# A change to a kernel

A Trainium2 kernel in raw Bass. Each change is traced through the code before it is run; then its result is given, and at the end why.

## The inputs

From the reference program:

~~~python
D_MODEL = 1024
BATCH = 1
SEQ = 256
DEPTH = 1
DEC_BATCH = 8
DEC_SEQ = 4
PAST_LEN = 256
PAGE_SIZE = 128
HEAD_DIM = 64
H_A = 8
HKV_A = 1
G_A = H_A // HKV_A
H_IDX = 8
D_IDX = 64
TOPK_A_MAX = 256
H_B = 8
HKV_B = 2
G_B = H_B // HKV_B
MOBA_BLOCK = 256
TOPK_B = 3
D_FF = 2752
ROPE_THETA = 10000.0
EPS = 1e-6
Q_BLOCK = 128
W_QA = H_A * HEAD_DIM
W_KA = HKV_A * HEAD_DIM
W_VA = HKV_A * HEAD_DIM
W_QI = H_IDX * D_IDX
W_KI = D_IDX
W_WI = H_IDX
W_QB = H_B * HEAD_DIM
W_KB = HKV_B * HEAD_DIM
W_VB = HKV_B * HEAD_DIM
N_IN = W_QA + W_KA + W_VA + W_QI + W_KI + W_WI + W_QB + W_KB + W_VB + 2 * D_MODEL
kernel_name = "hybrid_dsa_moba_macaron_step"
_drawn_inputs = setup_inputs
def setup_inputs(seed: int = 0) -> dict:
    key = jax.random.key(seed)
    ks = jax.random.split(key, 32)
    n_pages = PAST_LEN // PAGE_SIZE
    n_used = DEC_BATCH * n_pages
    n_pool = n_used + n_used // 4
    def nrm(k, shape, scale=1.0):
        return jax.random.normal(k, shape, jnp.float32) * scale
    def gain(k, shape):
        return 1.0 + 0.01 * jax.random.normal(k, shape, jnp.float32)
    page_table = jax.random.permutation(ks[7], n_pool)[:n_used].reshape(DEC_BATCH, n_pages).astype(jnp.int32)
    return {
        "x_prompt": nrm(ks[0], (BATCH, SEQ, D_MODEL)),
        "x_sample": nrm(ks[1], (DEC_BATCH, DEC_SEQ, D_MODEL)),
        "cache_k_a": nrm(ks[2], (DEPTH, n_pool, PAGE_SIZE, HKV_A, HEAD_DIM)),
        "cache_v_a": nrm(ks[3], (DEPTH, n_pool, PAGE_SIZE, HKV_A, HEAD_DIM)),
        "cache_kidx_a": nrm(ks[4], (DEPTH, n_pool, PAGE_SIZE, D_IDX)),
        "cache_k_b": nrm(ks[5], (DEPTH, n_pool, PAGE_SIZE, HKV_B, HEAD_DIM)),
        "cache_v_b": nrm(ks[6], (DEPTH, n_pool, PAGE_SIZE, HKV_B, HEAD_DIM)),
        "page_table": page_table,
        "ffn1_norm": gain(ks[8], (DEPTH, D_MODEL)),
        "ffn1_w_in": nrm(ks[9], (DEPTH, D_MODEL, 2 * D_FF), D_MODEL ** -0.5),
        "ffn1_w_out": nrm(ks[10], (DEPTH, D_FF, D_MODEL), D_FF ** -0.5),
        "mix_norm": gain(ks[11], (DEPTH, D_MODEL)),
        "w_in": nrm(ks[12], (DEPTH, D_MODEL, N_IN), D_MODEL ** -0.5),
        "q_norm_a": gain(ks[13], (DEPTH, HEAD_DIM)),
        "k_norm_a": gain(ks[14], (DEPTH, HEAD_DIM)),
        "q_norm_b": gain(ks[15], (DEPTH, HEAD_DIM)),
        "k_norm_b": gain(ks[16], (DEPTH, HEAD_DIM)),
        "gate_bias": nrm(ks[17], (DEPTH, 2 * D_MODEL), 0.01),
        "w_up_a": nrm(ks[18], (DEPTH, H_A * HEAD_DIM, D_MODEL), (H_A * HEAD_DIM) ** -0.5),
        "w_up_b": nrm(ks[19], (DEPTH, H_B * HEAD_DIM, D_MODEL), (H_B * HEAD_DIM) ** -0.5),
        "w_out": nrm(ks[20], (DEPTH, D_MODEL, D_MODEL), D_MODEL ** -0.5),
        "ffn2_norm": gain(ks[21], (DEPTH, D_MODEL)),
        "ffn2_w_in": nrm(ks[22], (DEPTH, D_MODEL, 2 * D_FF), D_MODEL ** -0.5),
        "ffn2_w_out": nrm(ks[23], (DEPTH, D_FF, D_MODEL), D_FF ** -0.5),
    }
def setup_inputs(seed=0):
    import zlib
    import numpy as np
    out = dict(_drawn_inputs(seed))
    spreads = {}
    factors = {'ffn1_norm': 7.722,
     'mix_norm': 4.898,
     'q_norm_a': 52.953,
     'k_norm_a': 32.371,
     'q_norm_b': 56.998,
     'k_norm_b': 22.032,
     'gate_bias': 64.0,
     'ffn2_norm': 42.088}
    for name, (base, spread) in spreads.items():
        noise = np.random.default_rng([zlib.crc32(name.encode()), seed]).standard_normal(out[name].shape)
        drawn = base * np.exp(spread * noise) if base else spread * noise
        out[name] = __import__('jax').numpy.asarray(drawn.astype(out[name].dtype))
    for name, factor in factors.items():
        out[name] = (out[name] * factor).astype(out[name].dtype)
    return out
~~~

## The kernel

This version passes the check below. Parts that the changes do not touch are left out, as marked.

~~~python
from contextlib import ExitStack
import numpy as np
import concourse.bass as bass
from concourse import mybir
F32 = mybir.dt.float32
F32R = mybir.dt.float32r
BF16 = mybir.dt.bfloat16
I32 = mybir.dt.int32
ALU = mybir.AluOpType
ACT = mybir.ActivationFunctionType
AX = mybir.AxisListType.X
P = 128
EPS = 1e-6
ROPE_THETA = 10000.0
NEG = -float(2.0 ** 100)
TAKEN = -3.0e38
TAKEN_LIMIT = -2.0e38
NP_TOK, N_SEQ, N_NEW = 256, 8, 4
NS_TOK = N_SEQ * N_NEW
N = NP_TOK + NS_TOK
PAST = 256
PAGE = 128
NPG = PAST // PAGE
HD = 64
HEADS = 8
TOPK_PROMPT = NP_TOK // 4
TOPK_SAMPLE = (PAST + N_NEW) // 4
NK_S = PAST + NS_TOK
D = 1024
KB = D // P
DFF = 2752
FB = -(-DFF // P)
FTAIL = DFF - (FB - 1) * P
NR, NU = 6, 4
AHEAD = NU
C_ID, C_SWAP, C_BLK, C_ONE = 0, P, 2 * P, 3 * P
C_COS, C_SIN = 4 * P, 4 * P + N
C_CAUSAL = C_SIN + N
C_MASKS = C_CAUSAL + 2 * P
C_EXP = C_MASKS + NK_S
C_EXPT = C_EXP + 2 * P
C_HSEL = C_EXPT + 2 * NS_TOK
C_ALL = C_HSEL + HEADS
def shape_constants():
    c = np.zeros((P, C_ALL), np.float32)
    half = HD // 2
    inv = (np.float32(ROPE_THETA) ** (-np.arange(half, dtype=np.float32) / np.float32(half))).astype(np.float32)
    pos = np.concatenate([np.arange(NP_TOK), np.tile(PAST + np.arange(N_NEW), N_SEQ)]).astype(np.float32)
    ang = (pos[None, :] * inv[:, None]).astype(np.float32)
    c[:, C_COS:C_COS + N] = np.tile(np.cos(ang), (4, 1))
    c[:, C_SIN:C_SIN + N] = np.tile(np.concatenate([-np.sin(ang), np.sin(ang)]), (2, 1))
    p = np.arange(P)
    c[p ^ half, C_SWAP + p] = 1.0
    c[p, C_ID + p] = 1.0
    c[:, C_BLK:C_BLK + P] = (p[:, None] // HD == p[None, :] // HD) / HD
    c[:, C_ONE:C_ONE + P] = 1.0 / D
    keys = np.arange(2 * P)
    c[:, C_CAUSAL:C_CAUSAL + 2 * P] = np.where(keys[None, :] <= P + p[:, None], 0.0, NEG)
    b, t = np.arange(NS_TOK) // N_NEW, np.arange(NS_TOK) % N_NEW
# ... lines 60 to 69 left out
    units, first = [], {}
# ... lines 71 to 101 left out
    def project(*cols):
        units.append((KB, sum(w for w, _ in cols), [(0, P, 0, KB, sum(w for w, _ in cols[:i]), w, "w_in", 0, at)
                                                    for i, (w, at) in enumerate(cols)]))
# ... lines 105 to 126 left out
def packed_weights(weights):
    units, _ = weight_plan()
    out = np.zeros((len(units), P, KB, P), np.float32)
    for v, (_, _, pieces) in enumerate(units):
        for p0, np_, k0, nk, c0, w, name, r0, s0 in pieces:
            piece = weights[name][r0:r0 + nk * np_, s0:s0 + w].reshape(nk, np_, w)
            out[v, p0:p0 + np_, k0:k0 + nk, c0:c0 + w] = piece.transpose(1, 0, 2)
    return out
U_QI, U_KA, U_KI, U_KB, U_VB, U_VW, U_QB, U_QA, U_GATE, U_END = 0, 4, 5, 6, 7, 8, 9, 13, 17, 33
NORMED = [U_KA, U_KB] + list(range(U_QB, U_QA + 4))
LAST_QUERY = {U_KB: 0, U_QB + 3: 1, U_QA + 3: 2}
ROTATED = [u for u in range(U_GATE) if u not in (U_VB, U_VW)]
GAIN_OF = {U_KA: 41, U_KB: 43} | {u: 42 for u in range(U_QB, U_QB + 4)} | {u: 40 for u in range(U_QA, U_QA + 4)}
GAIN_ROWS = 44
T_VB, T_VA, T_WI, T_ALL = 0, 2 * HD, 3 * HD, 3 * HD + HEADS
X_PARTS = ((0, 2), (2, 4), (4, KB))
WARM = 16
Y_PARTS = ((0, 4), (4, 6), (6, 7), (7, KB))
IDX, MOBA, DSA = 0, 1, 2
N_STEPS = 24
STEPS_OF_SLOT = {12 + i: [2 * i, 2 * i + 1] for i in range(4)} | {17 + 2 * i: [8 + 2 * i, 9 + 2 * i] for i in range(8)}
TOK_SLOT, SCORE_SLOT = 11, 16
ROT_DELAY = 3
SEARCH_SLOT, SEARCH_STEPS = 20, 3
def step_kind(m):
    kind, a = divmod(m, 8)
    return (kind, 1, a) if a < 4 else (kind, 0, a - 4) if a < 6 else (kind, 2, a - 6)
def step_heads(form, i):
    return (i % 2, [i - i % 2, i - i % 2 + 1], 2 * P) if form == 1 else (i, [0, 1, 2, 3], P)
def out_group(m):
    kind, form, i = step_kind(m)
    g = (kind - 1) * 3 + {1: 0, 0: 1, 2: 2}[form]
    return g, i == {1: 3, 0: 1, 2: 1}[form]
def build(nc, a, o):
    units, first = weight_plan()
    ctx = ExitStack()
    with ctx:
        sems = {}
        def sem(name):
            sems[name] = ctx.enter_context(nc.semaphore(name))
            return sems[name]
        here = [-(-nc.sbuf_base // 128) * 128]
        def sb(name, shape, dt=F32, at=None):
            size = int(np.prod(shape[1:])) * (2 if dt == BF16 else 4)
            where = here[0] if at is None else at
            t = nc.alloc_sbuf_tensor_at(name, shape, dt, offset=where)
            if at is None:
                here[0] += -(-size // 32) * 32
            return t, where
        def new(name, shape, dt=F32):
            return sb(name, shape, dt)[0]
# ... lines 178 to 185 left out
        warm, _ = sb("warm", [P, 512], BF16, at=at_hlo)
        blk = lambda i: at_h + i * N * 4
        sq, _ = sb("sq", [P, KB, N], at=blk(0))
        qi, _ = sb("qi", [P, 4, N], at=blk(0))
        qb, _ = sb("qb", [P, 4, N], at=blk(4))
        qa, _ = sb("qa", [P, 4, N], at=blk(8))
        bhi, _ = sb("bhi", [P, 4, N], F32R, at=blk(0))
        blo, _ = sb("blo", [P, 4, N], F32R, at=blk(12))
        ahi, _ = sb("ahi", [P, 4, N], F32R, at=blk(4))
        alo, _ = sb("alo", [P, 4, N], F32R, at=blk(16))
        gates, _ = sb("gates", [P, 16, N], at=blk(20))
        kv, _ = sb("kv", [P, 5, N], at=blk(36))
        roots, _ = sb("roots", [P, 2, N], at=blk(41))
        masksb, _ = sb("masksb", [NS_TOK, NK_S], BF16, at=blk(43))
        expb, _ = sb("expb", [NS_TOK, 2 * P], BF16, at=blk(43) + 2 * NK_S)
        kt, at_kt = sb("kt", [P, 3, N_SEQ, PAST])
        kt_pages = kt[:, :, :, :].rearrange("p c b (j k) -> p c (b j) k", k=PAGE)
        mhi, _ = sb("mhi", [P, KB, N], F32R, at=blk(36))
        mlo, _ = sb("mlo", [P, KB, N], F32R, at=at_kt)
# ... lines 205 to 216 left out
        eps_col = new("eps_col", [P, 16])
        rot_tmp = tmp[:, :, 0, :]
# ... lines 219 to 238 left out
        ps = [ctx.enter_context(nc.psum_tensor(f"ps{i}", [P, 512], F32)) for i in range(8)]
        zloc = ([qi[:, i, :] for i in range(4)] + [kv[:, i, :] for i in range(5)]
                + [qb[:, i, :] for i in range(4)] + [qa[:, i, :] for i in range(4)])
        KT_OF = {IDX: 0, MOBA: 1, DSA: 2}
        Q_OF = {IDX: qi, MOBA: qb, DSA: qa}
        K_OF = {IDX: kv[:, 1, :], MOBA: kv[:, 2, :], DSA: kv[:, 0, :]}
        c_ = lambda at, n, rows_=P: cst[0:rows_, at:at + n]
# ... lines 246 to 250 left out
        (squares_ready, ms_done, root_ready, n_hi, n_lo) = [sem(s) for s in
            "squares_ready ms_done root_ready n_hi n_lo".split()]
        w_hi, w_lo, unit_done = [sem(s) for s in "w_hi w_lo unit_done".split()]
        first_hi, first_lo, x_squared = [sem(s) for s in "first_hi first_lo x_squared".split()]
        (gate_scaled, silu_done, pair_free, prod_ready, h_hi, h_lo, down_evac) = [sem(s) for s in
            "gate_scaled silu_done pair_free prod_ready h_hi h_lo down_evac".split()]
        (z_ready, zsq_ready, zg_ready, zms_done, zroot_ready, zrstd_ready, zn_ready) = [sem(s) for s in
            "z_ready zsq_ready zg_ready zms_done zroot_ready zrstd_ready zn_ready".split()]
        swapped, rot_ready, rot_cos, z_final = [sem(s) for s in "swapped rot_ready rot_cos z_final".split()]
        (tok_T, tok_ready, va2_ready, wi_ready, wexp_ps, wexp_ready) = [sem(s) for s in
            "tok_T tok_ready va2_ready wi_ready wexp_ps wexp_ready".split()]
        qz_zero, qz_ready = [sem(s) for s in "qz_zero qz_ready".split()]
        (logits_done, max_done, soft_done, rinv_ready, probs_ready, probsT_done, probsT_ready) = [sem(s) for s in
            "logits_done max_done soft_done rinv_ready probs_ready probsT_done probsT_ready".split()]
        pv_done, out_hi, out_lo = [sem(s) for s in "pv_done out_hi out_lo".split()]
        idx_acc, score_ps, score_ready, sel_ready = [sem(s) for s in "idx_acc score_ps score_ready sel_ready".split()]
        (up_b_done, sig_ready, a_gated, b_gated, m_scaled, m_hi, m_lo, o_evac) = [sem(s) for s in
            "up_b_done sig_ready a_gated b_gated m_scaled m_hi m_lo o_evac".split()]
        dve_chain, pool_chain = [sem(s) for s in "dve_chain pool_chain".split()]
        LOOP_UNITS, LOOP_PAIRS = 12, 6
        G_LOOPS = FB // 2 // 3
        G_HEAD = 2
        D_LOOPS = D // P // 4
        FIRST_HALF = KB // 2
        PAGE_DMAS = 16 * 7 * N_SEQ * NPG
        MS_AFTER = (2, 1)
        MS_BANK = (7, 0, 7)
        BANKS_FREE = 3
        DOWN_FREE = 3
        UP_A_BANK = (0, 1, 4, 5)
        UP_B_BANK = (7, 6, 2, 3)
        def landed(v):
            return 16 * (v // NR + 1)
        LANDED_A_TURN = 16 * (LOOP_UNITS // NR)
        def x_part(k):
            return next(i for i, (a_, b_) in enumerate(X_PARTS) if a_ <= k < b_)
        def index_among(u, those):
            return those.index(u)
        def sample_columns(ap, kind, s):
            order = "p (b s m t) -> p s m b t" if kind == MOBA else "p (b m s t) -> p s m b t"
            return ap.rearrange(order, b=N_SEQ, m=4, s=2, t=N_NEW)[:, s]
        def z_bank(u):
            return (6, 7, 1, 2)[u] if u < 4 else 6 + u % 2
        def last_of_bank(u):
            return u - 2 if u >= 6 else u - 4
        def out_views(t, bank, kind, form):
            if form < 2:
                return [(t[:, :, form * P:(form + 1) * P], bank[:, :].rearrange("p (m q) -> p m q", m=4))]
            halves = [slice(s * HD, (s + 1) * HD) for s in range(2)]
            return [(t[h, :, NP_TOK:N].rearrange("p m (b t) -> p m b t", t=N_NEW),
                     sample_columns(bank[h, 0:2 * P], kind, s)) for s, h in enumerate(halves)]
        block = ctx.enter_context(nc.Block())
        @block.sync
        def _(sp):
            def load_x(i):
                k0, k1 = X_PARTS[i]
                sp.dma_start(x[:, k0:k1, :], a["x"][:, k0:k1, :]).then_inc(x_in[i], 16)
            def load(v, it=None):
                at = 0 if it is None else LOOP_UNITS * it
                if v >= NR:
                    sp.wait_ge(w_hi, v - NR + 1 + at)
                    sp.wait_ge(w_lo, v - NR + 1 + at)
                nk = units[v][0]
                src = a["weights"][v] if it is None else a["weights"][bass.ds(v + at, 1)].rearrange("u p k c -> (u p) k c")
                if v == 0:
                    half = slice(0, FIRST_HALF)
                    sp.dma_start(raw[:, 0, half, :], src[:, half, :]).then_inc(first_in, 16)
                    load_x(0)
                    load_x(1)
                    half = slice(FIRST_HALF, KB)
                    sp.dma_start(raw[:, 0, half, :], src[:, half, :]).then_inc(raw_in[0], 16)
                    load_x(2)
                else:
                    sp.dma_start(raw[:, v % NR, 0:nk, :], src[:, 0:nk, :]).then_inc(raw_in[v % NR], 16)
            for f in (1, 2):
                g0, d0 = first[f"G{f}"], first[f"D{f}"]
                for v in range(g0, g0 + LOOP_UNITS):
                    load(v)
                with sp.Fori(0, G_LOOPS - 1) as it:
                    for v in range(g0 + LOOP_UNITS, g0 + 2 * LOOP_UNITS):
                        load(v, it)
                for v in range(g0 + G_LOOPS * LOOP_UNITS, d0):
                    load(v)
                with sp.Fori(0, D_LOOPS) as it:
                    for v in range(d0, d0 + LOOP_UNITS):
                        load(v, it)
                if f == 1:
                    for v in range(first["P"], first["G2"]):
                        load(v)
            for k0, k1 in Y_PARTS:
                sp.wait_ge(down_evac, DOWN_FREE + KB + k1)
                sp.dma_start(o["y"][:, k0:k1, :], x[:, k0:k1, :]).then_inc(out_done, 16)
            sp.wait_ge(out_done, 16 * (5 + len(Y_PARTS)))
        @block.gpsimd
        def _(pool):
            pool_ops = [0]
            def squares(r, ready, base):
                n = pool_ops[0]
                for k in range(KB + 1):
                    if k < KB:
                        pool.wait_ge(ready, base + k + 1)
                        if k >= 3:
                            pool.wait_ge(pool_chain, n + 2 * k - 2)
                        dst = sq_block[k % 2] if k else ssq
                        nc.gpsimd.tensor_tensor(dst, x[:, k, :], x[:, k, :], ALU.mult).then_inc(pool_chain, 1)
                    if k >= 2:
                        pool.wait_ge(pool_chain, n + 2 * k - 2)
                        ins = nc.gpsimd.tensor_tensor(ssq, ssq, sq_block[(k - 1) % 2], ALU.add)
                        ins.then_inc(*((pool_chain, 1) if k < KB else (squares_ready, 1)))
                pool_ops[0] += 2 * KB - 2
            for k in range(1, KB):
                pool.wait_ge(x_squared, k + 1)
                if k >= 2:
                    pool.wait_ge(pool_chain, k - 1)
                ins = nc.gpsimd.tensor_tensor(ssq, sq[:, 0, :] if k == 1 else ssq, sq[:, k, :], ALU.add)
                ins.then_inc(*((pool_chain, 1) if k < KB - 1 else (squares_ready, 1)))
            pool_ops[0] = KB - 2
            nc.gpsimd.dma_start(ptab[:], a["page_table"].rearrange("a b -> (a b)")[None, :]).then_inc(ptab_in, 16)
            pool.wait_ge(ptab_in, 16)
            n_pool = a["cache_v_a"].shape[0]
            with pool.Fori(0, N_SEQ * NPG) as i:
# ... lines 372 to 380 left out
            def sample_queries(kind):
                if kind == IDX:
                    nc.gpsimd.memset(qz[:], 0.0).then_inc(qz_zero, 1)
                    pool.wait_ge(qz_zero, 1)
                for s in range(2):
                    half = slice(s * HD, (s + 1) * HD)
                    dst = sample_columns(qz[half, kind, :], kind, s)
                    src = Q_OF[kind][half, :, NP_TOK:N].rearrange("p m (b t) -> p m b t", t=N_NEW)
                    nc.gpsimd.tensor_copy(dst, src).then_inc(qz_ready, 1)
                    pool.wait_ge(qz_ready, 2 * kind + s + 1)
            def weigh(m):
                kind, form, i = step_kind(m)
                nh, w = {1: (2, 2 * P), 0: (4, P), 2: (1, NK_S)}[form]
                pool.wait_ge(rinv_ready, m - 7)
                pool.wait_ge(soft_done, m + 1)
                pv = probs[:, m % 2, 0:nh * w].rearrange("p (h k) -> p h k", h=nh)
                r = rinv[:, 4 * m:4 * m + nh].unsqueeze(2).to_broadcast([P, nh, w])
                nc.gpsimd.tensor_tensor(pv, pv, r, ALU.mult).then_inc(probs_ready, 1)
            for u in range(U_END):
                if u - 1 != NORMED[-1]:
                    for m in STEPS_OF_SLOT.get(u, []):
                        if 8 <= m:
                            weigh(m)
                if u - ROT_DELAY in ROTATED:
                    i = index_among(u - ROT_DELAY, ROTATED)
                    z = zloc[u - ROT_DELAY]
                    pool.wait_ge(swapped, i + 1)
                    nc.gpsimd.tensor_tensor(z, z, c_(C_COS, N), ALU.mult).then_inc(rot_cos, 1)
                    pool.wait_ge(rot_cos, i + 1)
                    pool.wait_ge(rot_ready, i + 1)
                    nc.gpsimd.tensor_tensor(z, z, rot_tmp[:, i % 2, :], ALU.add).then_inc(z_final, 1)
                    if u - ROT_DELAY in LAST_QUERY:
                        pool.wait_ge(z_final, i + 1)
                        sample_queries(LAST_QUERY[u - ROT_DELAY])
                if u - 1 == NORMED[-1]:
                    for m in STEPS_OF_SLOT.get(u, []):
                        weigh(m)
                if u - 1 in NORMED:
                    i = index_among(u - 1, NORMED)
                    pool.wait_ge(zg_ready, i + 1)
                    pool.wait_ge(zrstd_ready, i + 1)
                    nc.gpsimd.tensor_tensor(zloc[u - 1], zloc[u - 1], roots[:, i % 2, :], ALU.mult).then_inc(zn_ready, 1)
                if u == TOK_SLOT:
                    pool.wait_ge(tok_ready, 3)
                    for s in range(2):
                        nc.gpsimd.tensor_copy(va2[:, s * HD:(s + 1) * HD], tok[0:NS_TOK, 2, T_VA:T_WI]).then_inc(va2_ready, 1)
                        pool.wait_ge(va2_ready, s + 1)
            squares(2, o_evac, 0)
        @block.scalar
        def _(act):
            act.dma_start(gains[:], a["gain_cols"]).then_inc(gains_in, 16)
            def split_hi(v, it=0):
                nk, w, _ = units[v]
                act.wait_ge(raw_in[v % NR], landed(v) + LANDED_A_TURN * it)
                if v >= NU:
                    act.wait_ge(unit_done, v - NU + 1 + LOOP_UNITS * it)
                nc.scalar.activation(whi[:, v % NU, 0:nk, 0:w], raw[:, v % NR, 0:nk, 0:w], ACT.Copy)\
                    .then_inc(w_hi, 1)
            def first_split_hi(v, half):
                if v or half:
                    act.wait_ge(raw_in[v], 16)
                else:
                    act.wait_ge(first_in, 16)
                ks = slice(half * FIRST_HALF, (half + 1) * FIRST_HALF)
                nc.scalar.activation(whi[:, v, ks, :], raw[:, v, ks, :], ACT.Copy).then_inc(w_hi if half else first_hi, 1)
            def square(k):
                nc.scalar.activation(sq[:, k, :], x[:, k, :], ACT.Square).then_inc(x_squared, 1)
            preloads = [0]
            act.wait_ge(masks_ready, 1)
            def preload(function):
                c = 5 + preloads[0]
                preloads[0] += 1
                nc.scalar.activation(eps_col[:, c:c + 1], eps_col[:, 0:1], function)
            def root(r):
                act.wait_ge(ms_done, r + 1)
                nc.scalar.activation(rms, ps[MS_BANK[r]][:, 0:N], ACT.Sqrt, bias=eps_col[:, 0:1]).then_inc(root_ready, 1)
            def norm_hi(r, k, it=0):
                if r == 0:
                    act.wait_ge(x_in[x_part(k)], 16)
                elif r == 1:
                    act.wait_ge(down_evac, DOWN_FREE + k + 1 + 4 * it)
                else:
                    act.wait_ge(o_evac, k + 1)
                at = slice(k, k + 1) if isinstance(it, int) else bass.ds(4 * it + k, 1)
                g = slice(KB * r + k, KB * r + k + 1) if isinstance(it, int) else bass.ds(4 * it + KB * r + k, 1)
                nc.scalar.activation(nhi[:, at, :], x[:, at, :], ACT.Copy, scale=gains[:, g]).then_inc(n_hi, 1)
# ... lines 467 to 502 left out
            def gate_up(f):
                for p in range(G_HEAD):
                    pair(f, p)
                with act.Fori(0, G_LOOPS) as it:
                    for p in range(G_HEAD, G_HEAD + LOOP_PAIRS):
                        pair(f, p, it)
                for p in range(G_HEAD + G_LOOPS * LOOP_PAIRS, FB):
                    pair(f, p)
            def down_turn(it):
                v0 = first["D1"]
                for j in range(LOOP_UNITS):
                    if j % 6 >= 4:
                        norm_hi(1, 2 * (j // 6) + j % 6 - 4, it)
                    split_hi(v0 + j + AHEAD, it)
# ... lines 517 to 520 left out
            def evict(m):
                n = m - 8
                act.wait_ge(probsT_done, n + 1)
                if n >= 2:
                    act.wait_ge(pv_done, n - 1)
                if step_kind(m)[1] == 2:
                    nc.scalar.activation(probsT[:, n % 2, 0:256], ps[2 + n % 2][:, 0:256], ACT.Copy)
                    nc.scalar.activation(probsT[0:NS_TOK, n % 2, 256:384], ps[2 + n % 2][0:NS_TOK, 256:384],
                                         ACT.Copy).then_inc(probsT_ready, 1)
                else:
                    nc.scalar.activation(probsT[:, n % 2, :], ps[2 + n % 2][:, :], ACT.Copy).then_inc(probsT_ready, 1)
# ... lines 532 to 552 left out
            def outputs_hi(m):
                if m >= 8 and out_group(m)[1]:
                    g = out_group(m)[0]
                    kind, form, _ = step_kind(m)
                    act.wait_ge(pv_done, m - 8 + 1)
                    dst_t = bhi if kind == MOBA else ahi
                    for dst, src in out_views(dst_t, ps[5 - g % 2], kind, form):
                        ins = nc.scalar.activation(dst, src, ACT.Copy)
                    ins.then_inc(out_hi, 1)
            for u in range(U_END):
# ... lines 563 to 569 left out
                if u == TOK_SLOT:
                    for t in range(3):
                        r = P if t < 2 else NS_TOK
                        act.wait_ge(tok_T, t + 1)
                        nc.scalar.activation(tok[0:r, t, :], ps[(2, 3, 0)[t]][0:r, 0:T_ALL], ACT.Copy).then_inc(tok_ready, 1)
                    act.wait_ge(z_final, index_among(U_KB, ROTATED) + 1)
                    for name, b, w in (("k_a", 0, HD), ("kidx", 1, HD), ("k_b", 2, P), ("v_b", 3, P), ("v_a", 4, HD)):
                        act.dma_start(o[name], kv[0:w, b, :]).then_inc(out_done, 16)
# ... lines 578 to 580 left out
                if u == 0:
                    preload(ACT.Sqrt)
                    root(1)
                if u - 1 in NORMED:
                    i = index_among(u - 1, NORMED)
                    act.wait_ge(zms_done, i + 1)
                    if i >= 2:
                        act.wait_ge(zn_ready, i - 1)
                    nc.scalar.activation(roots[:, i % 2, :], ps[5][:, 0:N], ACT.Sqrt, bias=eps_col[:, 0:1]).then_inc(zroot_ready, 1)
                    if i == len(NORMED) - 1:
                        preload(ACT.Exp)
                if u in NORMED:
                    i = index_among(u, NORMED)
                    z = zloc[u]
                    act.wait_ge(z_ready, u + 1)
                    if i >= 2:
                        act.wait_ge(zms_done, i - 1)
                    nc.scalar.activation(act_tmp[:, i % 2, 0, :], z, ACT.Square).then_inc(zsq_ready, 1)
                    act.wait_ge(zsq_ready, i + 1)
                    nc.scalar.activation(z, z, ACT.Copy, scale=gains[:, GAIN_OF[u]:GAIN_OF[u] + 1]).then_inc(zg_ready, 1)
                if last_root:
                    for m in STEPS_OF_SLOT.get(u, []):
# ... lines 603 to 607 left out
            def gate(j):
                for b in (j, 8 + j):
                    act.wait_ge(z_ready, U_GATE + b + 1)
                    nc.scalar.activation(gates[:, b, :], gates[:, b, :], ACT.Sigmoid,
                                         bias=gains[:, 24 + b:25 + b]).then_inc(sig_ready, 1)
            gate(0)
            outputs_hi(N_STEPS - 1)
# ... lines 615 to 634 left out
        def _(dve):
            chained = [0]
            def link(ins):
                chained[0] += 1
                ins.then_inc(dve_chain, 1)
                dve.wait_ge(dve_chain, chained[0])
            def split_lo(v, it=0):
                nk, w, _ = units[v]
                dve.wait_ge(w_hi, v + 1 + LOOP_UNITS * it)
                nc.vector.tensor_tensor(wlo[:, v % NU, 0:nk, 0:w], raw[:, v % NR, 0:nk, 0:w],
                                        whi[:, v % NU, 0:nk, 0:w].bitcast(F32), ALU.subtract).then_inc(w_lo, 1)
            def first_split_lo(v, half):
                if half:
                    dve.wait_ge(w_hi, v + 1)
                else:
                    dve.wait_ge(first_hi, v + 1)
                ks = slice(half * FIRST_HALF, (half + 1) * FIRST_HALF)
                nc.vector.tensor_tensor(wlo[:, v, ks, :], raw[:, v, ks, :], whi[:, v, ks, :].bitcast(F32),
                                        ALU.subtract).then_inc(w_lo if half else first_lo, 1)
# ... lines 654 to 660 left out
            def norm_lo(r, k, it=0):
                dve.wait_ge(n_hi, KB * r + k + 1 + 4 * it)
                at = slice(k, k + 1) if isinstance(it, int) else bass.ds(4 * it + k, 1)
                g = slice(KB * r + k, KB * r + k + 1) if isinstance(it, int) else bass.ds(4 * it + KB * r + k, 1)
                nc.vector.scalar_tensor_tensor(nlo[:, at, :], x[:, at, :], gains[:, g], nhi[:, at, :].bitcast(F32),
                                               ALU.mult, ALU.subtract).then_inc(n_lo, 1)
            def inverse_rms(r):
                dve.wait_ge(root_ready, r + 1)
                link(nc.vector.reciprocal(rstd[:], rms))
# ... lines 670 to 714 left out
            def gate_up(f):
                for p in range(G_HEAD):
                    pair(f, p)
                with dve.Fori(0, G_LOOPS) as it:
                    for p in range(G_HEAD, G_HEAD + LOOP_PAIRS):
                        pair(f, p, it)
                for p in range(G_HEAD + G_LOOPS * LOOP_PAIRS, FB):
                    pair(f, p)
# ... lines 723 to 748 left out
            def search_step(c):
                for work, rounds, final, mask, last_count in searches:
                    r = work.shape[0]
                    if 0 <= c < rounds:
                        link(nc.vector.max(best[0:r, :], work[:]))
                        if c == rounds - 1 and last_count:
                            link(nc.vector.memset(best[0:r, last_count:8], TAKEN))
                        link(nc.vector.match_replace(work[:], best[0:r, :], work[:], TAKEN))
                    if c == rounds:
                        link(nc.vector.tensor_scalar(work[:], work[:], TAKEN_LIMIT, NEG, ALU.is_gt, ALU.mult))
                        nc.vector.tensor_tensor(final[:], work[:], mask, ALU.add).then_inc(sel_ready, 1)
                    c -= rounds + 1
            def attend(m):
                if 8 <= m < N_STEPS:
                    kind, form, i = step_kind(m)
                    nh, w = {1: (2, 2 * P), 0: (4, P), 2: (1, NK_S)}[form]
                    dve.wait_ge(logits_done, m + 1)
                    nc.vector.tensor_reduce(nmax[:, 4 * m:4 * m + nh], ps[m % 2][:, 0:nh * w].rearrange("p (h k) -> p h k", h=nh),
                                            AX, ALU.max, negate=True).then_inc(max_done, 1)
                if m == 8:
                    dve.wait_ge(score_ps, 2)
                    nc.vector.tensor_tensor(acc_s[:], ps[3][0:NS_TOK, 0:NK_S], c_(C_MASKS, NK_S, NS_TOK), ALU.add)\
                        .then_inc(score_ready, 1)
                    dve.wait_ge(score_ready, 1)
            def attend_late(m):
                if m < 6:
                    kind, form, i = step_kind(m)
                    half, blocks, w = step_heads(form, i)
                    acc = acc1 if form == 1 else acc0
                    mask = c_(C_CAUSAL, 2 * P) if form == 1 else c_(C_CAUSAL + P, P)
                    dve.wait_ge(soft_done, m + 1)
                    for j, b in enumerate(blocks):
                        h = 2 * b + half
                        ins = nc.vector.scalar_tensor_tensor(
                            acc[:], probs[:, m % 2, j * w:(j + 1) * w], wi_p[:, form, h:h + 1],
                            mask if i == 0 and j == 0 else acc[:], ALU.mult, ALU.add)
                        if j == len(blocks) - 1:
                            ins.then_inc(idx_acc, 1)
                            dve.wait_ge(idx_acc, m + 1)
                        else:
                            link(ins)
                if 8 <= m < N_STEPS:
                    nh = {1: 2, 0: 4, 2: 1}[step_kind(m)[1]]
                    dve.wait_ge(soft_done, m + 1)
                    nc.vector.reciprocal(rinv[:, 4 * m:4 * m + nh], rsum[:, 4 * m:4 * m + nh]).then_inc(rinv_ready, 1)
            def outputs_lo(m):
                if m >= 8 and out_group(m)[1]:
                    g = out_group(m)[0]
                    kind, form, _ = step_kind(m)
                    dve.wait_ge(out_hi, g + 1)
                    lo_t, hi_t = (blo, bhi) if kind == MOBA else (alo, ahi)
                    for (dst, src), (hi, _) in zip(out_views(lo_t, ps[5 - g % 2], kind, form),
                                                   out_views(hi_t, ps[5 - g % 2], kind, form)):
                        ins = nc.vector.tensor_tensor(dst, src, hi.bitcast(F32), ALU.subtract)
                    ins.then_inc(out_lo, 1)
            for u in range(U_END):
                for m in STEPS_OF_SLOT.get(u, []):
# ... lines 806 to 818 left out
                if u < U_GATE:
                    w = units[vp + u][1]
                    nc.vector.tensor_tensor(zloc[u][0:w], bank[0:w, 0:N], rstd[0:w, :], ALU.mult).then_inc(z_ready, 1)
                else:
                    nc.vector.tensor_tensor(gates[:, u - U_GATE, :], bank[:, 0:N], rstd[:], ALU.mult).then_inc(z_ready, 1)
                if u:
                    split_lo(vp + u + AHEAD)
                for m in STEPS_OF_SLOT.get(u, []):
                    outputs_lo(m - 2)
                if u - ROT_DELAY in ROTATED:
                    i = index_among(u - ROT_DELAY, ROTATED)
                    dve.wait_ge(swapped, i + 1)
                    if i >= 2:
                        dve.wait_ge(z_final, i - 1)
                    nc.vector.tensor_tensor(rot_tmp[:, i % 2, :], ps[4][:, 0:N], c_(C_SIN, N), ALU.mult).then_inc(rot_ready, 1)
                for m in late:
                    attend_late(m)
                if u - 1 in NORMED:
                    i = index_among(u - 1, NORMED)
                    dve.wait_ge(zroot_ready, i + 1)
                    nc.vector.reciprocal(roots[:, i % 2, :], roots[:, i % 2, :]).then_inc(zrstd_ready, 1)
                if u == TOK_SLOT:
                    dve.wait_ge(tok_ready, 3)
                    nc.vector.tensor_scalar(wi_p[:], tok[:, 0:2, T_WI:T_ALL], HEADS ** -0.5, HD ** -0.5,
                                            ALU.mult, ALU.mult).then_inc(wi_ready, 1)
                    dve.wait_ge(wi_ready, 1)
                    dve.wait_ge(wexp_ps, 1)
# ... lines 846 to 849 left out
                    for g in range(2):
                        nc.vector.tensor_scalar(wexp[:, g, :], c_(C_EXPT + g * NS_TOK, NS_TOK), wcol[:, g:g + 1], None,
                                                ALU.mult).then_inc(wexp_ready, 1)
            vu = first["U"]
            def merged_lo(j):
                dve.wait_ge(m_hi, j + 1)
                nc.vector.tensor_tensor(mlo[:, j, :], tmp[:, j % 2, 0, :], mhi[:, j, :].bitcast(F32), ALU.subtract).then_inc(m_lo, 1)
            def gate_b(j):
                dve.wait_ge(sig_ready, 2 * j + 2)
                dve.wait_ge(up_b_done, j + 1)
                nc.vector.tensor_tensor(gates[:, 8 + j, :], gates[:, 8 + j, :], ps[UP_B_BANK[j % 4]][:, 0:N],
                                        ALU.mult).then_inc(b_gated, 1)
            gate_b(0)
            outputs_lo(N_STEPS - 1)
# ... lines 864 to 866 left out
            for j in range(8):
                dve.wait_ge(unit_done, vu + j + 1)
                nc.vector.tensor_tensor(gates[:, j, :], gates[:, j, :], ps[UP_A_BANK[j % 4]][:, 0:N],
                                        ALU.mult).then_inc(a_gated, 1)
                dve.wait_ge(a_gated, j + 1)
                dve.wait_ge(b_gated, j + 1)
# ... lines 873 to 893 left out
        def _(pe):
# ... lines 895 to 913 left out
            def tail_block(v, out):
                last = units[v][0] - 1
                nc.tensor.matmul(out[:, 0:N], whi[:, v % NU, last, :], hhi[:, FB - 1, :], start=False, stop=False)
                nc.tensor.matmul(out[:, 0:N], wlo[:, v % NU, last, :], hhi[:, FB - 1, :],
                                 start=False, stop=True).then_inc(unit_done, 1)
# ... lines 919 to 922 left out
            def mean_square(r):
                if r == 0:
                    pe.wait_ge(consts_in, 16)
                pe.wait_ge(squares_ready, r + 1)
                nc.tensor.matmul(ps[MS_BANK[r]][:, 0:N], c_(C_ONE, P), ssq, start=True, stop=True).then_inc(ms_done, 1)
            normed = lambda k: (nhi[:, k, :], nlo[:, k, :], P)
            def pair(f, p, it=0, r=None):
                v = first[f"G{f}"] + 2 * p
                pe.wait_ge(pair_free, (f - 1) * FB + p + 1 + LOOP_PAIRS * it)
                for g in range(2):
                    if r is not None and g == 0:
                        unit(v + g, ps[2 * (p % 3) + g], normed, it, x_sem=n_lo, x_base=KB * r)
                    else:
                        unit(v + g, ps[2 * (p % 3) + g], normed, it)
                    if p < G_HEAD and 2 * p + g == MS_AFTER[f - 1]:
                        mean_square((0, 2)[f - 1])
            def gate_up(f, r):
                for p in range(G_HEAD):
                    pair(f, p, r=r if p == 0 else None)
                with pe.Fori(0, G_LOOPS) as it:
                    for p in range(G_HEAD, G_HEAD + LOOP_PAIRS):
                        pair(f, p, it)
                v = first[f"G{f}"] + 2 * (FB - 2)
                for i, (p, g) in enumerate(((FB - 2, 0), (FB - 1, 0), (FB - 2, 1))):
                    if g == 0:
                        pe.wait_ge(pair_free, (f - 1) * FB + p + 1)
                    unit(v + i, ps[2 * (p % 3) + g], normed)
            def down_turn(f, it, q0=0):
                v = first[f"D{f}"] + 6 * q0
                for q in range(2):
                    pe.wait_ge(down_evac, KB * (f - 1) + 2 * (q0 + q) + DOWN_FREE - 2 + 4 * it)
                    for t in range(3):
                        pe.wait_ge(h_lo, (f - 1) * FB + min(FB, KB * (t + 1)))
                        for m in range(2):
                            hidden = lambda k, t=t: (hhi[:, KB * t + k, :], hlo[:, KB * t + k, :], P)
                            unit(v + 6 * q + 2 * t + m, ps[(6, 4)[q] + m], hidden, it, start=t == 0, stop=t == 2,
                                 kl=range(KB if t < 2 else FB - 1 - 2 * KB), done=None if t < 2 else False)
                            if t == 2:
                                tail_block(v + 6 * q + 2 * t + m, ps[(6, 4)[q] + m])
# ... lines 962 to 1011 left out
            def sample_scores():
                pe.wait_ge(wexp_ready, 2)
                for g in range(2):
                    pe.wait_ge(soft_done, 6 + g + 1)
                    nc.tensor.matmul(ps[3][0:NS_TOK, 0:NK_S], wexp[:, g, :], probs[:, g, 0:NK_S],
                                     start=g == 0, stop=g == 1).then_inc(score_ps, 1)
# ... lines 1018 to 1035 left out
            def outputs(m):
# ... lines 1037 to 1039 left out
                bank = ps[5 - g % 2]
                pe.wait_ge(probsT_ready, n + 2)
                if i == 0 and g >= 2:
                    pe.wait_ge(out_lo, g - 1)
                if n == 0:
                    pe.wait_ge(zroot_ready, len(NORMED))
                if g == 1 and i == 0:
                    pe.wait_ge(rot_ready, len(ROTATED))
                if form == 2:
                    if kind == DSA:
                        pe.wait_ge(va2_ready, 2)
                    v_new = va2[:, :] if kind == DSA else tok[0:NS_TOK, 2, T_VB:T_VA]
                    for i in range(2):
                        pT = probsT[:, i, :]
# ... lines 1054 to 1082 left out
            for u in range(U_END):
# ... lines 1084 to 1086 left out
                if u == TOK_SLOT:
                    pe.wait_ge(z_ready, U_VW + 1)
                    for t in range(3):
                        r = P if t < 2 else NS_TOK
# ... lines 1091 to 1094 left out
                if u >= 4:
                    pe.wait_ge(z_ready, last_of_bank(u) + 1)
                unit(vp + u, ps[z_bank(u)], normed, x_sem=n_lo if u == 0 else None, x_base=KB)
                if u == 0:
                    mean_square(1)
                if u - 1 in NORMED:
                    i = index_among(u - 1, NORMED)
                    pe.wait_ge(zsq_ready, i + 1)
                    if i:
                        pe.wait_ge(zroot_ready, i)
                    nc.tensor.matmul(ps[5][:, 0:N], c_(C_BLK, P), act_tmp[:, i % 2, 0, :], start=True, stop=True).then_inc(zms_done, 1)
                if u - ROT_DELAY in ROTATED:
                    i = index_among(u - ROT_DELAY, ROTATED)
                    pe.wait_ge(z_ready, u - ROT_DELAY + 1)
                    if u - ROT_DELAY in NORMED:
                        pe.wait_ge(zn_ready, index_among(u - ROT_DELAY, NORMED) + 1)
                    if i:
                        pe.wait_ge(rot_ready, i)
                    nc.tensor.matmul(ps[4][:, 0:N], c_(C_SWAP, P), zloc[u - ROT_DELAY], start=True, stop=True).then_inc(swapped, 1)
                if u == TOK_SLOT:
                    pe.wait_ge(tok_ready, 3)
                    for g in range(2):
                        ins = nc.tensor.matmul(ps[3][:, g * HEADS:(g + 1) * HEADS], c_(C_EXP + g * P, P, NS_TOK),
                                               tok[0:NS_TOK, 2, T_WI:T_ALL], start=True, stop=True)
                    ins.then_inc(wexp_ps, 1)
# ... lines 1120 to 1130 left out
            pe.wait_ge(out_lo, 3)
            pe.wait_ge(z_ready, U_END - 1)
            up_b(0)
            outputs(N_STEPS - 2)
            pe.wait_ge(z_ready, U_END)
            up_b(1)
            up_b(2)
# ... lines 1138 to 1155 left out
WIDE_GAINS = "ffn1_norm mix_norm ffn2_norm gate_bias".split()
HEAD_GAINS = "q_norm_a k_norm_a q_norm_b k_norm_b".split()
LAYER_WEIGHTS = "ffn1_w_in ffn1_w_out w_in w_up_a w_up_b w_out ffn2_w_in ffn2_w_out".split()
def kernel(**inputs):
# ... lines 1160 to 1166 left out
    rows = [get(n).reshape(-1, P) for n in WIDE_GAINS] + [np.tile(get(n).reshape(1, HD), (1, 2)) for n in HEAD_GAINS]
# ... lines 1168 to 1177 left out
    a = {n: nc.dram_tensor(f"in_{n}", v.shape, mybir.dt.from_np(v.dtype), kind="ExternalInput").ap()
         for n, v in laid.items()}
    o = {"y": nc.dram_tensor("out_y", (P, KB, N), F32, kind="ExternalOutput").ap()}
    for name, w in (("k_a", HD), ("v_a", HD), ("kidx", HD), ("k_b", P), ("v_b", P)):
        o[name] = nc.dram_tensor(f"out_{name}", (w, N), F32, kind="ExternalOutput").ap()
# ... lines 1183 to 1191 left out
~~~

## The check

Each version is built for the chip and then run in the instruction-level simulator with its race detector on. The run must end, and the outputs must be finite and agree with the reference within bounds. A version can fail by a data race, a semaphore race, a deadlock, NaN or inf, wrong values, a read of memory that it has not written, or a refusal by the build. The simulator fills memory that was never written with NaN and refuses most reads of bytes that still belong to an earlier tile.

## Change 1, to the kernel above

~~~diff
--- before.py
+++ after.py
@@ -33,8 +33,8 @@
 FTAIL = DFF - (FB - 1) * P
 NR, NU = 6, 4
 AHEAD = NU
-C_ID, C_SWAP, C_BLK, C_ONE = 0, P, 2 * P, 3 * P
-C_COS, C_SIN = 4 * P, 4 * P + N
+C_ID, C_BLK, C_ONE = 0, P, 2 * P
+C_COS, C_SIN = 3 * P, 3 * P + N
 C_CAUSAL = C_SIN + N
 C_MASKS = C_CAUSAL + 2 * P
 C_EXP = C_MASKS + NK_S
@@ -50,7 +50,6 @@
     c[:, C_COS:C_COS + N] = np.tile(np.cos(ang), (4, 1))
     c[:, C_SIN:C_SIN + N] = np.tile(np.concatenate([-np.sin(ang), np.sin(ang)]), (2, 1))
     p = np.arange(P)
-    c[p ^ half, C_SWAP + p] = 1.0
     c[p, C_ID + p] = 1.0
     c[:, C_BLK:C_BLK + P] = (p[:, None] // HD == p[None, :] // HD) / HD
     c[:, C_ONE:C_ONE + P] = 1.0 / D
@@ -147,6 +146,8 @@
 STEPS_OF_SLOT = {12 + i: [2 * i, 2 * i + 1] for i in range(4)} | {17 + 2 * i: [8 + 2 * i, 9 + 2 * i] for i in range(8)}
 TOK_SLOT, SCORE_SLOT = 11, 16
 ROT_DELAY = 3
+N_ROOTS = 4
+HALF_HD = HD // 2
 SEARCH_SLOT, SEARCH_STEPS = 20, 3
 def step_kind(m):
     kind, a = divmod(m, 8)
@@ -195,7 +196,7 @@
         alo, _ = sb("alo", [P, 4, N], F32R, at=blk(16))
         gates, _ = sb("gates", [P, 16, N], at=blk(20))
         kv, _ = sb("kv", [P, 5, N], at=blk(36))
-        roots, _ = sb("roots", [P, 2, N], at=blk(41))
+        roots, _ = sb("roots", [P, N_ROOTS, N], at=blk(16))
         masksb, _ = sb("masksb", [NS_TOK, NK_S], BF16, at=blk(43))
         expb, _ = sb("expb", [NS_TOK, 2 * P], BF16, at=blk(43) + 2 * NK_S)
         kt, at_kt = sb("kt", [P, 3, N_SEQ, PAST])
@@ -254,9 +255,9 @@
         first_hi, first_lo, x_squared = [sem(s) for s in "first_hi first_lo x_squared".split()]
         (gate_scaled, silu_done, pair_free, prod_ready, h_hi, h_lo, down_evac) = [sem(s) for s in
             "gate_scaled silu_done pair_free prod_ready h_hi h_lo down_evac".split()]
-        (z_ready, zsq_ready, zg_ready, zms_done, zroot_ready, zrstd_ready, zn_ready) = [sem(s) for s in
-            "z_ready zsq_ready zg_ready zms_done zroot_ready zrstd_ready zn_ready".split()]
-        swapped, rot_ready, rot_cos, z_final = [sem(s) for s in "swapped rot_ready rot_cos z_final".split()]
+        (z_ready, zsq_ready, zg_ready, zms_done, zroot_ready, zrstd_ready) = [sem(s) for s in
+            "z_ready zsq_ready zg_ready zms_done zroot_ready zrstd_ready".split()]
+        swapped, rot_ready, rot_cos, rot_sum, z_final = [sem(s) for s in "swapped rot_ready rot_cos rot_sum z_final".split()]
         (tok_T, tok_ready, va2_ready, wi_ready, wexp_ps, wexp_ready) = [sem(s) for s in
             "tok_T tok_ready va2_ready wi_ready wexp_ps wexp_ready".split()]
         qz_zero, qz_ready = [sem(s) for s in "qz_zero qz_ready".split()]
@@ -268,6 +269,8 @@
             "up_b_done sig_ready a_gated b_gated m_scaled m_hi m_lo o_evac".split()]
         dve_chain, pool_chain = [sem(s) for s in "dve_chain pool_chain".split()]
         LOOP_UNITS, LOOP_PAIRS = 12, 6
+        SWAP_AFTER = 11
+        SWAP_INC = 16 * P // HALF_HD
         G_LOOPS = FB // 2 // 3
         G_HEAD = 2
         D_LOOPS = D // P // 4
@@ -322,6 +325,18 @@
                     load_x(2)
                 else:
                     sp.dma_start(raw[:, v % NR, 0:nk, :], src[:, 0:nk, :]).then_inc(raw_in[v % NR], 16)
+            def swap_halves(u):
+                i = index_among(u, ROTATED)
+                if u in NORMED:
+                    sp.wait_ge(zg_ready, index_among(u, NORMED) + 1)
+                else:
+                    sp.wait_ge(z_ready, u + 1)
+                if i >= 2:
+                    sp.wait_ge(z_final, i - 1)
+                for b in range(P // HALF_HD):
+                    to = (b ^ 1) * HALF_HD
+                    sp.dma_start(rot_tmp[to:to + HALF_HD, i % 2, :],
+                                 zloc[u][b * HALF_HD:(b + 1) * HALF_HD]).then_inc(swapped, 16)
             for f in (1, 2):
                 g0, d0 = first[f"G{f}"], first[f"D{f}"]
                 for v in range(g0, g0 + LOOP_UNITS):
@@ -337,6 +352,8 @@
                 if f == 1:
                     for v in range(first["P"], first["G2"]):
                         load(v)
+                        if v - first["P"] - SWAP_AFTER in ROTATED:
+                            swap_halves(v - first["P"] - SWAP_AFTER)
             for k0, k1 in Y_PARTS:
                 sp.wait_ge(down_evac, DOWN_FREE + KB + k1)
                 sp.dma_start(o["y"][:, k0:k1, :], x[:, k0:k1, :]).then_inc(out_done, 16)
@@ -404,22 +421,23 @@
                 if u - ROT_DELAY in ROTATED:
                     i = index_among(u - ROT_DELAY, ROTATED)
                     z = zloc[u - ROT_DELAY]
-                    pool.wait_ge(swapped, i + 1)
+                    normed_u = u - ROT_DELAY in NORMED
+                    pool.wait_ge(swapped, SWAP_INC * (i + 1))
                     nc.gpsimd.tensor_tensor(z, z, c_(C_COS, N), ALU.mult).then_inc(rot_cos, 1)
                     pool.wait_ge(rot_cos, i + 1)
                     pool.wait_ge(rot_ready, i + 1)
-                    nc.gpsimd.tensor_tensor(z, z, rot_tmp[:, i % 2, :], ALU.add).then_inc(z_final, 1)
+                    nc.gpsimd.tensor_tensor(z, z, rot_tmp[:, i % 2, :], ALU.add).then_inc(rot_sum if normed_u else z_final, 1)
+                    if normed_u:
+                        n = index_among(u - ROT_DELAY, NORMED)
+                        pool.wait_ge(rot_sum, n + 1)
+                        pool.wait_ge(zrstd_ready, n + 1)
+                        nc.gpsimd.tensor_tensor(z, z, roots[:, n % N_ROOTS, :], ALU.mult).then_inc(z_final, 1)
                     if u - ROT_DELAY in LAST_QUERY:
                         pool.wait_ge(z_final, i + 1)
                         sample_queries(LAST_QUERY[u - ROT_DELAY])
                 if u - 1 == NORMED[-1]:
                     for m in STEPS_OF_SLOT.get(u, []):
                         weigh(m)
-                if u - 1 in NORMED:
-                    i = index_among(u - 1, NORMED)
-                    pool.wait_ge(zg_ready, i + 1)
-                    pool.wait_ge(zrstd_ready, i + 1)
-                    nc.gpsimd.tensor_tensor(zloc[u - 1], zloc[u - 1], roots[:, i % 2, :], ALU.mult).then_inc(zn_ready, 1)
                 if u == TOK_SLOT:
                     pool.wait_ge(tok_ready, 3)
                     for s in range(2):
@@ -584,9 +602,9 @@
                 if u - 1 in NORMED:
                     i = index_among(u - 1, NORMED)
                     act.wait_ge(zms_done, i + 1)
-                    if i >= 2:
-                        act.wait_ge(zn_ready, i - 1)
-                    nc.scalar.activation(roots[:, i % 2, :], ps[5][:, 0:N], ACT.Sqrt, bias=eps_col[:, 0:1]).then_inc(zroot_ready, 1)
+                    if i >= N_ROOTS:
+                        act.wait_ge(z_final, index_among(NORMED[i - N_ROOTS], ROTATED) + 1)
+                    nc.scalar.activation(roots[:, i % N_ROOTS, :], ps[5][:, 0:N], ACT.Sqrt, bias=eps_col[:, 0:1]).then_inc(zroot_ready, 1)
                     if i == len(NORMED) - 1:
                         preload(ACT.Exp)
                 if u in NORMED:
@@ -796,6 +814,8 @@
                     g = out_group(m)[0]
                     kind, form, _ = step_kind(m)
                     dve.wait_ge(out_hi, g + 1)
+                    if g == 3:
+                        dve.wait_ge(z_final, len(ROTATED))
                     lo_t, hi_t = (blo, bhi) if kind == MOBA else (alo, ahi)
                     for (dst, src), (hi, _) in zip(out_views(lo_t, ps[5 - g % 2], kind, form),
                                                    out_views(hi_t, ps[5 - g % 2], kind, form)):
@@ -827,16 +847,14 @@
                     outputs_lo(m - 2)
                 if u - ROT_DELAY in ROTATED:
                     i = index_among(u - ROT_DELAY, ROTATED)
-                    dve.wait_ge(swapped, i + 1)
-                    if i >= 2:
-                        dve.wait_ge(z_final, i - 1)
-                    nc.vector.tensor_tensor(rot_tmp[:, i % 2, :], ps[4][:, 0:N], c_(C_SIN, N), ALU.mult).then_inc(rot_ready, 1)
+                    dve.wait_ge(swapped, SWAP_INC * (i + 1))
+                    nc.vector.tensor_tensor(rot_tmp[:, i % 2, :], rot_tmp[:, i % 2, :], c_(C_SIN, N), ALU.mult).then_inc(rot_ready, 1)
                 for m in late:
                     attend_late(m)
                 if u - 1 in NORMED:
                     i = index_among(u - 1, NORMED)
                     dve.wait_ge(zroot_ready, i + 1)
-                    nc.vector.reciprocal(roots[:, i % 2, :], roots[:, i % 2, :]).then_inc(zrstd_ready, 1)
+                    nc.vector.reciprocal(roots[:, i % N_ROOTS, :], roots[:, i % N_ROOTS, :]).then_inc(zrstd_ready, 1)
                 if u == TOK_SLOT:
                     dve.wait_ge(tok_ready, 3)
                     nc.vector.tensor_scalar(wi_p[:], tok[:, 0:2, T_WI:T_ALL], HEADS ** -0.5, HD ** -0.5,
@@ -1043,8 +1061,6 @@
                     pe.wait_ge(out_lo, g - 1)
                 if n == 0:
                     pe.wait_ge(zroot_ready, len(NORMED))
-                if g == 1 and i == 0:
-                    pe.wait_ge(rot_ready, len(ROTATED))
                 if form == 2:
                     if kind == DSA:
                         pe.wait_ge(va2_ready, 2)
@@ -1103,14 +1119,6 @@
                     if i:
                         pe.wait_ge(zroot_ready, i)
                     nc.tensor.matmul(ps[5][:, 0:N], c_(C_BLK, P), act_tmp[:, i % 2, 0, :], start=True, stop=True).then_inc(zms_done, 1)
-                if u - ROT_DELAY in ROTATED:
-                    i = index_among(u - ROT_DELAY, ROTATED)
-                    pe.wait_ge(z_ready, u - ROT_DELAY + 1)
-                    if u - ROT_DELAY in NORMED:
-                        pe.wait_ge(zn_ready, index_among(u - ROT_DELAY, NORMED) + 1)
-                    if i:
-                        pe.wait_ge(rot_ready, i)
-                    nc.tensor.matmul(ps[4][:, 0:N], c_(C_SWAP, P), zloc[u - ROT_DELAY], start=True, stop=True).then_inc(swapped, 1)
                 if u == TOK_SLOT:
                     pe.wait_ge(tok_ready, 3)
                     for g in range(2):
~~~

### Trace

1. The diff, hunk by hunk.
- Constants: `C_SWAP` and its matrix go; the columns after `C_BLK` move down by P.
- `N_ROOTS = 4` and `HALF_HD = 32` are added.
- `roots` grows from two blocks at `blk(41)` to four at `blk(16)`.
- Semaphores: `zn_ready` goes, `rot_sum` comes.
- `SWAP_AFTER = 11`, `SWAP_INC = 16 * 128 // 32 = 64`.
- Sync: `swap_halves` issues four DMAs from `zloc[u]` into `rot_tmp`, all on `swapped`, called between weight loads.
- Pool: the multiply by `roots` moves after the rotation.
- ACT: the `roots` reuse wait becomes `z_final`, four units back.
- DVE: `outputs_lo` waits `z_final` at g == 3, the sine multiply is in place in `rot_tmp`, and the reciprocal uses `N_ROOTS`.
- PE: the swap matmul with its waits goes, and so does the `rot_ready` wait in `outputs`.

2. Arithmetic. Does the swap agree with the old matrix? Source block b of 32 partitions goes to block b^1, which is p ^ 32. Order of normalisation: `roots` came from the `C_BLK` matmul, equal over each 64 partitions. Both halves of a head share the factor, so scaling after rotation equals scaling before. The gain is per partition and is applied before `zg_ready`, which the DMA awaits. The values agree up to rounding.

3. Memory of `roots`. Blocks 16 to 19 are those of `alo`; `blo` ends at 16 and `gates` starts at 20. Can `alo` overwrite live roots? `alo` is written for kind DSA, g = 3, 4, 5. The first group ends at m = 19, and `outputs_lo(19)` comes in slot 29. It waits `z_final >= len(ROTATED)`, 15 units (0 to 16 without 7 and 8). The last pool read of `roots` precedes that increment. Closed. Earlier contents of the region belong to the FFN; the first root write waits `zms_done`, a matmul issued after the down matmuls that feed this stage.

4. Reuse of `roots`. `NORMED` is 4, 6, 9 to 16. For i = 4 (u = 11, ACT slot 12) ACT waits for unit 4's `z_final`, which pool makes in slot 7. For i = 9 (u = 16, slot 17) it waits for unit 12, pool slot 15. The multiply by roots is the op that increments `z_final`, so the old reader is done. No cycle appears.

5. Pool chain. For a normed unit: cosine multiply, `rot_cos` wait, `rot_ready` wait, add on `rot_sum`, wait `n + 1`, `zrstd_ready` wait, multiply on `z_final`. Rotated order and normed order agree, so the counts n + 1 and i + 1 are exact. All operands are in SBUF, legal for GPSIMD.

6. Removed PE waits. `rot_ready` in `outputs` kept bank 4 from the swap matmul's reader; no swap now uses bank 4. The `z_ready` and `zn_ready` waits belonged to the swap matmul alone. The logits waits are left out of the print.

7. WAR on `rot_tmp`. Set i goes to slot i % 2 after `z_final >= i - 1`, meaning rotation i - 2 has been added. DVE rewrites the same bytes after `swapped`. Each slot is protected provided that `swapped` means what it should.

8. Hang through sync? `swap_halves(u)` follows `load(P + u + 11)`, which waits `w_lo` for unit P + u + 5, split by DVE in slot u + 1. Its `z_final` wait needs the rotation two sets back, whose DMAs were issued already. With consecutive units that is pool slot u + 1, needing splits up to P + u + 5, loaded. For u = 16, v = P + 27, inside the loaded range. No cycle is visible.

9. The counting of `swapped`. Each set adds 4 × 16 = 64, and both DVE and pool wait `64 * (i + 1)`. Can set i + 1 be in flight while set i is not complete? For set i + 1 sync waits:
- `z_ready` or `zg_ready` of its own unit: DVE's slot-u `z_ready` precedes its rotation of u - 3, and says nothing of set i.
- `z_final >= i`: rotations 0 to i - 1 only.
- the load wait: for unit u, DVE has finished slot u, so the rotation of u - 3 at best.

Take units 1 and 2 (i = 1, 2). Set 2 waits `z_final >= 1`, which proves set 0 only. Its load waits show DVE has passed slot 2, where nothing is rotated, since unit 0 is rotated in slot 3. Nothing awaits set 1. So sets 1 and 2 may be in flight together.

10. What this does to the wait. DVE waits `swapped >= 128` for set 1. Set 0 gave 64; the remaining 64 can come from 60 increments of set 1 and 4 early ones of set 2. The Trainium skill's DMA page states that completion is not FIFO per issuing engine, and that two DMAs in flight on one semaphore let the later one's increments fill the earlier one's count, with stale partitions seen. The common sync queue therefore does not close this. DVE could then read rows of `rot_tmp[:, 1, :]` that have not landed, and pool could overwrite z while the DMA reads it.

11. Does the passing code share a DMA semaphore like this? `raw_in[v % NR]` is per slot, and its next load waits `w_hi`, made after the earlier landing. The halves of unit 0 use `first_in` and `raw_in[0]`, and x has one `x_in[i]` per part. `out_done` is shared, but its printed wait is for the full total. The new pattern, an intermediate threshold over overlapping DMAs, is absent from the printed lines. The four DMAs within one set are harmless.

12. Weighing. Arithmetic, `roots` placement, pool order and removed PE waits hold. The fault is the single `swapped` counter over adjacent sets. It is a wait that different increments can meet; the data race on `rot_tmp` and z follows from it. The forecast is a semaphore race, reported at the first overlapping sets. The remaining doubt is whether the simulator treats DMAs of one queue as ordered.

Verdict before the run: it fails with a semaphore race (chance of passing: 29 in 100).

### Result

The version failed with a semaphore race.

~~~text
SemaphoreRace: DVE (I-2885) waits for semaphore $142 swapped >= 64, which can be met by SP (I-447) (incremented it to 16), SP (I-448) (incremented it to 32), SP (I-449) (incremented it to 48), SP (I-450) (incremented it to 64) and also by SP (I-450) (incremented it to 64), SP (I-455) (incremented it to 80), SP (I-456) (incremented it to 96), SP (I-457) (incremented it to 112): on hardware the wait may pass after either.
~~~

## Trying a fix

Steps 9 and 10 found it. The DVE wait `swapped >= 64` is set 0's; I-447 to I-450 are its four DMAs, I-455 to I-457 three of set 1's, which can fill the count. Adjacent sets need separate counters, one per `rot_tmp` slot.

~~~diff
--- before.py
+++ after.py
@@ -258,5 +258,6 @@
         (z_ready, zsq_ready, zg_ready, zms_done, zroot_ready, zrstd_ready) = [sem(s) for s in
             "z_ready zsq_ready zg_ready zms_done zroot_ready zrstd_ready".split()]
-        swapped, rot_ready, rot_cos, rot_sum, z_final = [sem(s) for s in "swapped rot_ready rot_cos rot_sum z_final".split()]
+        swapped = [sem(f"swapped{s}") for s in range(2)]
+        rot_ready, rot_cos, rot_sum, z_final = [sem(s) for s in "rot_ready rot_cos rot_sum z_final".split()]
         (tok_T, tok_ready, va2_ready, wi_ready, wexp_ps, wexp_ready) = [sem(s) for s in
             "tok_T tok_ready va2_ready wi_ready wexp_ps wexp_ready".split()]
@@ -337,5 +338,5 @@
                     to = (b ^ 1) * HALF_HD
                     sp.dma_start(rot_tmp[to:to + HALF_HD, i % 2, :],
-                                 zloc[u][b * HALF_HD:(b + 1) * HALF_HD]).then_inc(swapped, 16)
+                                 zloc[u][b * HALF_HD:(b + 1) * HALF_HD]).then_inc(swapped[i % 2], 16)
             for f in (1, 2):
                 g0, d0 = first[f"G{f}"], first[f"D{f}"]
@@ -423,5 +424,5 @@
                     z = zloc[u - ROT_DELAY]
                     normed_u = u - ROT_DELAY in NORMED
-                    pool.wait_ge(swapped, SWAP_INC * (i + 1))
+                    pool.wait_ge(swapped[i % 2], SWAP_INC * (i // 2 + 1))
                     nc.gpsimd.tensor_tensor(z, z, c_(C_COS, N), ALU.mult).then_inc(rot_cos, 1)
                     pool.wait_ge(rot_cos, i + 1)
@@ -848,5 +849,5 @@
                 if u - ROT_DELAY in ROTATED:
                     i = index_among(u - ROT_DELAY, ROTATED)
-                    dve.wait_ge(swapped, SWAP_INC * (i + 1))
+                    dve.wait_ge(swapped[i % 2], SWAP_INC * (i // 2 + 1))
                     nc.vector.tensor_tensor(rot_tmp[:, i % 2, :], rot_tmp[:, i % 2, :], c_(C_SIN, N), ALU.mult).then_inc(rot_ready, 1)
                 for m in late:
~~~

Sets i and i + 2 share a counter, but set i + 2 waits for `z_final >= i + 1`, which follows the pool wait and, through `rot_ready`, the DVE wait of set i. Each threshold is then met by one set of DMAs. The 15 sets end at 512 and 448, and one semaphore is added. No wait between engines is added, so no new deadlock; a hidden race in left-out lines, once ordered by the removed PE waits, remains possible. Chance of passing: 84 in 100.

The patched version passed the check.

The pass confirms that one semaphore per `rot_tmp` slot removes the race, and no second fault showed in the left-out lines; the patched version was not run on a chip. It cures the fault and gives up nothing but one more semaphore: adjacent sets may still overlap. "Adjacent sets need separate counters" is too strong, since a wait for the previous set would also do, at the cost of that overlap.

## Why change 1 failed

The deciding rule, from the Trainium skill's DMA page, is that DMAs of one issuing engine do not complete in order, and that two in flight on one semaphore can fill each other's count. That page reports stale data on trn2 from this, so a chip can be harmed too. Before the change, PE matmuls, which complete in order, raised `swapped` by 1 each, and each waited `rot_ready` for the previous one.

The trace in hindsight. The forecast was right, and by the right cause. Steps 9 and 10 decided it, and they hold.

Steps 9 and 10 worked with sets 1 and 2 and a threshold of 128. The race was reported for the earlier pair, where even the `z_final` wait is absent.

The result settles the doubt of step 12: the checker does not take the increments of one semaphore by DMAs in flight together on one queue as ordered. The stale read of `rot_tmp` and the overwrite of z under the DMA, named in step 10, were not reported. They follow from the same early pass, and the patched version closes the way to both. Its pass agrees with steps 2 to 8.

To carry over. When DMAs replace an in-order producer behind a cumulative semaphore, check that the next set on that semaphore is issued only after the previous set has been awaited. A buffer guard two sets back does not order adjacent sets: give each buffer its own semaphore, or wait for the previous set before the next is issued.
